# A change to a kernel

A Trainium2 kernel in Tile. Each change is traced through the code before it is run; then its result is given, and at the end why.

## The inputs

From the reference program:

~~~python
D_MODEL = 1024
BATCH = 1
SEQ = 2048
DEPTH = 1
N_MIXERS = 2
N_HEADS = 16
HEAD_DIM = D_MODEL // N_HEADS
KV_LATENT = D_MODEL // 4
IDX_HEADS = 8
IDX_DIM = 64
TOPK_MAX = 256
Q_BLOCK = 128
POOL_WINDOWS = (2, 4, 8, 16)
POOL_GROUPS = len(POOL_WINDOWS)
POOL_GROUP_DIM = D_MODEL // POOL_GROUPS
D_FF = -(-(8 * D_MODEL) // (3 * 256)) * 256
Q_COLS = N_HEADS * HEAD_DIM
QIDX_COLS = IDX_HEADS * IDX_DIM
A_IN_DIM = Q_COLS + KV_LATENT + QIDX_COLS + IDX_DIM + IDX_HEADS
N_A_LAYERS = (DEPTH + N_MIXERS - 1) // N_MIXERS
N_B_LAYERS = DEPTH // N_MIXERS
DEEPNORM_ALPHA = (2 * DEPTH) ** 0.25
DEEPNORM_BETA = (8 * DEPTH) ** -0.25
LN_EPS = 1e-5
RMS_EPS = 1e-6
kernel_name = 'hybrid_dsa_pool_deepnorm'
_drawn_inputs = setup_inputs
def setup_inputs(seed: int = 0) -> dict:
    key = jax.random.key(seed)
    ks = jax.random.split(key, 17)
    nrm = jax.random.normal
    f32 = jnp.float32
    d = D_MODEL
    return {
        'x': nrm(ks[0], (BATCH, SEQ, d), f32),
        'a_w_in': nrm(ks[1], (N_A_LAYERS, d, A_IN_DIM), f32) * d ** -0.5,
        'a_w_uk': nrm(ks[2], (N_A_LAYERS, N_HEADS, KV_LATENT, HEAD_DIM), f32) * KV_LATENT ** -0.5,
        'a_w_uv': nrm(ks[3], (N_A_LAYERS, N_HEADS, KV_LATENT, HEAD_DIM), f32) * KV_LATENT ** -0.5,
        'a_kv_norm_g': 1.0 + 0.02 * nrm(ks[4], (N_A_LAYERS, KV_LATENT), f32),
        'a_w_o': nrm(ks[5], (N_A_LAYERS, Q_COLS, d), f32) * (Q_COLS ** -0.5) * DEEPNORM_BETA,
        'b_w_in': nrm(ks[6], (N_B_LAYERS, d, d), f32) * d ** -0.5,
        'b_w_grp': nrm(ks[7], (N_B_LAYERS, POOL_GROUPS, POOL_GROUP_DIM, POOL_GROUP_DIM), f32) * POOL_GROUP_DIM ** -0.5,
        'b_scale': 1.0 + 0.1 * nrm(ks[8], (N_B_LAYERS, d), f32),
        'b_w_o': nrm(ks[9], (N_B_LAYERS, d, d), f32) * (d ** -0.5) * DEEPNORM_BETA,
        'f_w_gu': nrm(ks[10], (DEPTH, d, 2 * D_FF), f32) * d ** -0.5,
        'f_w_down': nrm(ks[11], (DEPTH, D_FF, d), f32) * (D_FF ** -0.5) * DEEPNORM_BETA,
        'ln_mix_g': 1.0 + 0.02 * nrm(ks[12], (DEPTH, d), f32),
        'ln_mix_b': 0.02 * nrm(ks[13], (DEPTH, d), f32),
        'ln_ffn_g': 1.0 + 0.02 * nrm(ks[14], (DEPTH, d), f32),
        'ln_ffn_b': 0.02 * nrm(ks[15], (DEPTH, d), f32),
    }
def setup_inputs(seed=0):
    import zlib
    import numpy as np
    out = dict(_drawn_inputs(seed))
    spreads = {}
    factors = {'a_kv_norm_g': 8.0,
     'ln_mix_g': 2.771,
     'ln_ffn_g': 8.252,
     'ln_ffn_b': 8.229,
     'ln_mix_b': 6.164}
    for name, (base, spread) in spreads.items():
        noise = np.random.default_rng([zlib.crc32(name.encode()), seed]).standard_normal(out[name].shape)
        drawn = base * np.exp(spread * noise) if base else spread * noise
        out[name] = jnp.asarray(drawn.astype(out[name].dtype))
    for name, factor in factors.items():
        out[name] = (out[name] * factor).astype(out[name].dtype)
    return out
~~~

## The kernel

This version passes the check below. Parts that the changes do not touch are left out, as marked.

~~~python
import itertools
import math
from contextlib import ExitStack
import numpy as np
import concourse.bass as bass
import concourse.tile as tile
from concourse import mybir
from concourse.masks import make_identity
F32 = mybir.dt.float32
F32R = mybir.dt.float32r
F16 = mybir.dt.float16
BF16 = mybir.dt.bfloat16
I32 = mybir.dt.int32
U16 = mybir.dt.uint16
AF = mybir.ActivationFunctionType
ALU = mybir.AluOpType
AX = mybir.AxisListType
PSUM = bass.MemoryType.PSUM
DRAM = bass.MemoryType.DRAM
P = 128
D = 1024
T = 2048
KT = D // P
H = 16
HD = 64
NPAIR = H // 2
C = 256
IH = 8
TOPK = 256
DFF = 2816
NFF = DFF // P
NB = T // P
QUART = 512
NQUART = T // QUART
BPQ = QUART // P
ALPHA = 2.0 ** 0.25
NEG = -1.0e30
OFF_Q, OFF_C, OFF_QI, OFF_KI, OFF_WI = 0, 1024, 1280, 1792, 1856
WCOLS = 1056
XB = 8
NHI, NLO = 2, 3
ORDER = "i0 w0 k0 h0 i1 k1 i2 k2 i3 k3 h3 h2 h1".split()
BITS = {0: [(2, 3)], 1: [(4, 5), (6, 7)], 2: [(8, 9), (10, 11)], 3: [(12, 13), (14, 15)]}
SIGNS = {0: [], 1: [], 2: [], 3: []}
def chunks(n):
    assert n <= 1024 and n != 640
    return [(0, n)] if n <= 512 else [(0, 512), (512, n - 512)]
def wide(n):
    if n == 640:
        c = 384
    elif n <= 1024:
        return [(0, n)]
    else:
        c = {1152: 768, 1280: 768, 1408: 896, 1536: 768, 1664: 768, 1792: 896}.get(n, 1024)
    return [(0, c), (c, n - c)]
def trunk(tc, x, w_in, w_uk, w_uv, kv_g, w_o, w_gu, w_down, lm_g, lm_b, lf_g, lf_b, out, stop=99):
    nc = tc.nc
    store = nc.scalar
    es = ExitStack()
    cst = es.enter_context(tc.tile_pool(name="cst", bufs=1))
    dram = es.enter_context(tc.tile_pool(name="dram", bufs=1, space=DRAM))
    class Banks:
        def __init__(self, name, **tags):
            self.tags = tags
            self.name = name
        def __enter__(self):
            self.cm = tc.tile_pool(name=self.name, bufs=1, space=PSUM, reuse_waits="tile")
            self.pool = self.cm.__enter__()
            return self
        def __exit__(self, *a):
            return self.cm.__exit__(*a)
        def __call__(self, tag):
            n, w = self.tags[tag]
            return self.pool.tile([P, 512 * w], F32, name=tag, tag=tag, bufs=n)
    ident = cst.tile([P, P], F32, name="ident")
    make_identity(nc, ident)
    phalf = cst.tile([P, 1], F32, name="phalf")
    nc.vector.memset(phalf, -0.5)
    one = cst.tile([P, 1], F32, name="one")
    nc.vector.memset(one, 1.0)
    qis = dram.tile([2, IH * HD, T], F32, name="qis")
    qs = dram.tile([NPAIR, 2, P, T], F32, name="qs")
    ks = dram.tile([NPAIR, 2, P, T], F32, name="ks")
    vs = dram.tile([T, D], F32, name="vs")
    os_ = dram.tile([NPAIR, P, T], F32, name="os_")
    hs = dram.tile([T, D], F32, name="hs")
    ht = [dram.tile([KT, P, QUART], F32, name=f"ht{q}") for q in range(NQUART)]
    gs = dram.tile([NFF, P, T], F32, name="gs")
    wkv = dram.tile([4, 2, P, D], F32, name="wkv")
    xs = dram.tile([NQUART, KT, 2, P, QUART], F32, name="xs")
    def f(ap):
        return ap.bitcast(F32)
    def split_lo(lo, src, hi, eng=None):
        (eng or nc.vector).tensor_tensor(out=lo, in0=src, in1=f(hi), op=ALU.subtract)
    def rsqrt_small(pool, var, eps, scale, tag):
        v, y, t, z = (pool.tile([P, 1], F32, name=tag + c, tag=tag + c, bufs=3) for c in "vytz")
        nc.vector.tensor_scalar(out=v, in0=var, scalar1=scale, scalar2=eps, op0=ALU.mult, op1=ALU.add)
        nc.gpsimd.tensor_tensor(out=y, in0=v, in1=phalf, op=ALU.pow)
        nc.vector.tensor_tensor(out=t, in0=y, in1=y, op=ALU.mult)
        nc.vector.tensor_tensor(out=t, in0=t, in1=v, op=ALU.mult)
        nc.vector.tensor_scalar(out=t, in0=t, scalar1=-0.5, scalar2=1.5, op0=ALU.mult, op1=ALU.add)
        nc.vector.tensor_tensor(out=z, in0=t, in1=y, op=ALU.mult)
        return z
    def wview(t, dims):
        n = int(np.prod(dims))
        pat = {2: "p (a b) -> p a b", 3: "p (a b c) -> p a b c"}[len(dims)]
        return t[:, :n].rearrange(pat, **dict(zip("abc", dims)))
    def load_split(pool, tag, dims, loads, nraw=2, nhi=NHI, nlo=NLO, cols=WCOLS):
        raw = pool.tile([P, cols], F32, name=tag + "raw", tag=tag + "raw", bufs=nraw)
        hi = pool.tile([P, cols], F32R, name=tag + "hi", tag=tag + "hi", bufs=nhi)
        lo = pool.tile([P, cols], F32R, name=tag + "lo", tag=tag + "lo", bufs=nlo)
        n = int(np.prod(dims))
        for fn, src in loads:
            nc.sync.dma_start(out=fn(wview(raw, dims)), in_=src)
        nc.gpsimd.tensor_scalar(out=hi[:, :n], in0=raw[:, :n], scalar1=1.0, scalar2=1.0, op0=ALU.mult, op1=ALU.mult)
        split_lo(lo[:, :n], raw[:, :n], hi[:, :n], nc.gpsimd)
        return wview(hi, dims), wview(lo, dims)
    def transposed(pool, bk, tag, src, t0, bufs, natbufs=2, nat=None, spill=None):
        his, los = [], []
        for kt in range(KT):
# ... lines 121 to 125 left out
            else:
                xt = pool.tile([P, BPQ, P], F32, name=tag + "n", tag=tag + "n", bufs=natbufs)
# ... lines 128 to 132 left out
            hi = pool.tile([P, QUART], F32R, name=tag + "h", tag=tag + "h", bufs=bufs)
            lo = pool.tile([P, QUART], F32R, name=tag + "l", tag=tag + "l", bufs=bufs)
# ... lines 135 to 142 left out
    def reloaded(pool, tag, src, bufs):
        his, los = [], []
        for kt in range(KT):
            hi = pool.tile([P, QUART], F32R, name=tag + "h", tag=tag + "h", bufs=bufs)
            lo = pool.tile([P, QUART], F32R, name=tag + "l", tag=tag + "l", bufs=bufs)
            nc.sync.dma_start(out=f(hi), in_=src[kt, 0])
            nc.sync.dma_start(out=f(lo), in_=src[kt, 1])
            his.append(hi)
            los.append(lo)
        return his, los
    def mm3(o, terms):
        n = len(terms)
        for i, (lh, ll, rh, rl) in enumerate(terms):
            nc.tensor.matmul(o, lhsT=lh, rhs=rh, start=(i == 0), stop=False)
            nc.tensor.matmul(o, lhsT=lh, rhs=rl, start=False, stop=False)
            nc.tensor.matmul(o, lhsT=ll, rhs=rh, start=False, stop=(i == n - 1))
    w3 = w_in.rearrange("(kt p) c -> p kt c", p=P)
    class at:
        def __init__(self, p):
            self.new = p
        def __enter__(self):
            self.p = tc.cur_priority
            tc.cur_priority = self.new
        def __exit__(self, *a):
            tc.cur_priority = self.p
    def later():
        return at(tc.cur_priority + 1000000)
    mark = {}
    def kv_weights():
        for i, w in enumerate((w_uk, w_uv)):
            u3 = w.rearrange("h (kt p) d -> p kt h d", p=P)
            for g in range(2):
                raw, hi, lo = S[7 + g][:, :D], S[9][:, :D].bitcast(F32R), S[10][:, :D].bitcast(F32R)
                for k in range(2):
                    nc.sync.dma_start(out=wview(raw, (2, 8, HD))[:, k], in_=u3[:, k, 8 * g:8 * g + 8, :])
                nc.scalar.copy(hi, raw)
                split_lo(lo, raw, hi)
                store.dma_start(out=wkv[2 * i + g, 0], in_=f(hi))
                store.dma_start(out=wkv[2 * i + g, 1], in_=f(lo))
    def kv_load(pp, i):
        hi = pp.tile([P, WCOLS], F32R, name="whi", tag="whi", bufs=NHI)
        lo = pp.tile([P, WCOLS], F32R, name="wlo", tag="wlo", bufs=NLO)
        nc.sync.dma_start(out=f(hi)[:, :D], in_=wkv[i, 0])
        nc.sync.dma_start(out=f(lo)[:, :D], in_=wkv[i, 1])
        return wview(hi, (2, 8, HD)), wview(lo, (2, 8, HD))
    def evac(pp, o, scale, dst, tok):
        raw = pp.tile([P, QUART], F32, name="evr", tag="evr", bufs=2)
        hi = pp.tile([P, QUART], F32R, name="evh", tag="evh", bufs=2)
        lo = pp.tile([P, QUART], F32R, name="evl", tag="evl", bufs=2)
        nc.scalar.activation(raw, o, AF.Copy, scale=scale)
        nc.scalar.copy(hi, raw)
        nc.gpsimd.tensor_tensor(out=lo, in0=raw, in1=f(hi), op=ALU.subtract)
        store.dma_start(out=dst[0, :, tok], in_=f(hi))
        store.dma_start(out=dst[1, :, tok], in_=f(lo))
    def proj_tile(pp, bk, xx, loads):
        xh, xl = xx
        wh, wl = load_split(pp, "w", (KT, P), loads)
        o = bk("mm")
        mm3(o, [(wh[:, k, :], wl[:, k, :], xh[k], xl[k]) for k in range(KT)])
        return o
    def index_part(pp, bk, st, t):
        t0 = t * QUART
# ... lines 205 to 211 left out
        kh = pp.tile([P, QUART], F32R, name="kh", tag="evh", bufs=2)
# ... lines 213 to 222 left out
        cth = pp.tile([P, 2, QUART], F32R, name="cth")
        ctl = pp.tile([P, 2, QUART], F32R, name="ctl")
        st["ct"] = cth, ctl
        for a in range(BPQ):
# ... lines 227 to 231 left out
            sq = pp.tile([P, C], F32, name="sq", tag="cn", bufs=2)
            ss = pp.tile([P, 1], F32, name="ss", tag="ss", bufs=4)
            nc.scalar.activation(sq, cb[:, :C], AF.Square, accum_out=ss)
            rs = rsqrt_small(pp, ss, 1e-6, 1.0 / C, "rms")
            cn = pp.tile([P, C], F32, name="cn", tag="cn", bufs=2)
# ... lines 237 to 244 left out
    def scores(pp, bk, st, b):
        q0 = b * P
        wi = st["wi"][b]
        for h in range(IH):
            if h % 4 == 0:
                qd = pp.tile([P, 2, 4, P], F32R, name="qd", tag="qd", bufs=2)
# ... lines 251 to 254 left out
            for (w0, wn) in wide((b + 1) * P):
# ... lines 256 to 259 left out
                rl = pp.tile([P, 1024], F32, name="rl", tag="rl", bufs=2)
# ... lines 261 to 267 left out
        nc.gpsimd.affine_select(out=dg, in_=dg, pattern=[[-1, P]], compare_op=ALU.is_ge, fill=NEG, base=0, channel_multiplier=1)
    def heads_part(pp, bk, st, t, xx):
        t0 = t * QUART
        tok = slice(t0, t0 + QUART)
        if xx is None:
            xx = reloaded(pp, "x", xs[t], XB)
        for j in range(NPAIR):
            o = proj_tile(pp, bk, xx, [(lambda v: v, w3[:, :, j * P:(j + 1) * P])])
            evac(pp, o, 0.125, qs[j], tok)
    def kv_part(pp, bk, st, t):
        t0 = t * QUART
# ... lines 279 to 287 left out
        for g in range(2):
            wh, wl = kv_load(pp, 2 + g)
            for a in range(BPQ):
# ... lines 291 to 293 left out
                ve = pp.tile([P, 512], F32, name="ve", tag="evl", bufs=2)
                nc.scalar.copy(ve, o)
                store.dma_start(out=vs[t0 + a * P:t0 + (a + 1) * P, g * 512:(g + 1) * 512], in_=ve)
    def small(tk, tag, dt=F32, m=1, bufs=2):
        return tk.tile([P, m], dt, name=tag, tag=tag, bufs=bufs)
    def col(t, i):
        return t[:, i:i + 1]
    def topk_bits(tk, grp):
        n = len(grp)
        u = []
        for b in grp:
            L = (b + 1) * P
            v = tk.tile([P, T], BF16, name="v16", tag="v16", bufs=4)
# ... lines 307 to 309 left out
        ft = tk.tile([P, T], F32, name="ft", tag="ft", bufs=1)
        def count(data, thr):
            for i, b in enumerate(grp):
                L = (b + 1) * P
                nc.vector.tensor_scalar(out=ft.bitcast(data[i].dtype)[:, :L], in0=data[i][:, :L], scalar1=col(thr, i), scalar2=None,
                                        op0=ALU.is_ge, op1=ALU.add, accum_out=col(cnt, i))
# ... lines 316 to 334 left out
        lo = []
        for i, b in enumerate(grp):
            L = (b + 1) * P
            nc.vector.tensor_scalar(out=ft[:, :L], in0=S[b], scalar1=col(basef, i), scalar2=col(topf, i), op0=ALU.max, op1=ALU.min)
            v = tk.tile([P, T], U16, name="u16", tag="v16", bufs=4)
# ... lines 340 to 351 left out
    def topk_signs(tk, b):
        L = (b + 1) * P
        ps_ = tk.tile([P, T], BF16, name="sj", tag="v16", bufs=4)
        sm, g = small(tk, "ssum", bufs=4), small(tk, "sg", I32, bufs=4)
        nf = small(tk, "nf", I32, bufs=4)
        def signs(bias):
            nc.scalar.activation(ps_[:, :L], S[b], AF.Sign, bias=bias, accum_out=sm)
# ... lines 359 to 367 left out
        ft = tk.tile([P, T], F32, name="ft", tag="ft", bufs=1)
        fb, sgn, lo, hi, lo2, thr = (small(tk, "t" + k, I32) for k in ("fb", "sgn", "lo", "hi", "lo2", "thr"))
# ... lines 370 to 385 left out
    def select(tk, b, thr, ft):
        L = (b + 1) * P
        nthr, sgn, neq, r = (small(tk, "s" + k) for k in ("nthr", "sgn", "neq", "r"))
        nc.vector.tensor_scalar(out=nthr, in0=thr, scalar1=-1.0, scalar2=None, op0=ALU.mult)
        s = tk.tile([P, T], BF16, name="s", tag="v16", bufs=4)
        u = tk.tile([P, T], BF16, name="u", tag="v16", bufs=4)
# ... lines 392 to 399 left out
    def attention(ap, bk, qlo, nk, nsm):
        part = max(w for b in range(qlo // P, nk // P) for _, w in wide((b + 1) * P))
        pcopy = nc.scalar.copy if nk < T else nc.any.tensor_copy
        for j in range(NPAIR):
            mark["pair"] = tc.cur_priority
            kk = []
            for e in range(2):
                kt_ = ap.tile([P, nk], F32R, name="kk", tag="kk", bufs=4)
# ... lines 408 to 410 left out
            vv = ap.tile([P, nk // P, P], F32, name="vv", tag="vv", bufs=2)
            nc.sync.dma_start(out=vv, in_=vs[0:nk, j * P:(j + 1) * P].rearrange("(a p) c -> p a c", p=P))
            for g in range((nk - qlo) // 256):
# ... lines 414 to 416 left out
                su = ap.tile([P, 2, 2, 2], F32, name="su", tag="su", bufs=2)
                rsum = ap.tile([P, 4], F32, name="rsum", tag="rsum", bufs=2)
                for e in range(2):
                    slope = float(np.float32(2.0 ** (-8.0 * (2 * j + e + 1) / H)))
                    qd = ap.tile([P, 2, 256], F32R, name="aqd", tag="aqd", bufs=4)
                    for r in range(2):
                        nc.sync.dma_start(out=f(qd)[r * HD:(r + 1) * HD], in_=qs[j, :, e * HD:(e + 1) * HD, q0:q0 + 256].rearrange("c d t -> d c t"))
                    for i in range(2):
                        b = b0 + i
                        L = (b + 1) * P
                        mx = ap.tile([P, 2], F32, name="mx", tag="mx", bufs=4)
                        nm = ap.tile([P, 1], F32, name="nm", tag="nm", bufs=4)
                        ws = wide(L)
                        pr[e, i] = []
                        for wi_, (w0, wn) in enumerate(ws):
                            bh = ap.tile([P, part], F32, name="bh", tag="bh", bufs=3)
                            nc.gpsimd.tensor_scalar(out=bh[:, :wn], in0=S[b][:, w0:w0 + wn], scalar1=slope, scalar2=1.0, op0=ALU.mult, op1=ALU.mult)
                            sm = ap.tile([P, part], F32, name="sm", tag="sm", bufs=nsm)
# ... lines 435 to 453 left out
                def prob(e, i, kb):
                    for (w0, wn, sm) in pr[e, i]:
                        if w0 <= kb * P < w0 + wn:
                            return sm[:, kb * P - w0:(kb + 1) * P - w0]
                ob = bk("oc")
                for kb2 in range(0, b0 + 2, 2):
                    for e in range(2):
                        tp = bk("tp")
                        last = kb2 == b0
                        for k in range(2):
                            for i in range(2):
                                if last and k == 1 and i == 0:
                                    continue
                                at = (k * 2 + i) * P
                                nc.tensor.transpose(tp[:, at:at + P], prob(e, i, kb2 + k), ident)
                        pt = ap.tile([P, 512], F32, name="pt", tag="pt", bufs=6)
                        if last:
                            pcopy(pt[:, 0:256], tp[:, 0:256])
                            pcopy(pt[:, 384:512], tp[:, 384:512])
                        else:
                            pcopy(pt, tp)
                        for k in range(2):
                            kb = kb2 + k
                            lo_ = P if (last and k == 1) else 0
                            nc.tensor.matmul(ob[e * HD:(e + 1) * HD, lo_:256], lhsT=vv[:, kb, e * HD:(e + 1) * HD],
                                             rhs=pt[:, k * 256 + lo_:(k + 1) * 256], start=(kb == 0), stop=(kb == b0 + 1))
                rb = bk("tp")
                for i in range(2):
                    rr = ap.tile([P, 2, HD], F32, name="rr", tag="rr", bufs=2)
                    nc.vector.tensor_copy(rr, rsum[:, 2 * i:2 * i + 2].rearrange("p (e o) -> p e o", o=1).broadcast_to([P, 2, HD]))
                    nc.tensor.transpose(rb[:, i * P:(i + 1) * P], rr.rearrange("p e d -> p (e d)"), ident)
                rt = ap.tile([P, 256], F32, name="rt", tag="rt", bufs=2)
                nc.scalar.copy(rt, rb[:, :256])
                of = ap.tile([P, 256], F32, name="of", tag="of", bufs=2)
                nc.vector.tensor_tensor(out=of, in0=ob[:, :256], in1=rt, op=ALU.mult)
                store.dma_start(out=os_[j, :, q0:q0 + 256], in_=of)
    def ln_consts(pool, g, b, tag):
        gt = pool.tile([P, D], F32, name=tag + "g")
        bt = pool.tile([P, D], F32, name=tag + "b")
        nc.sync.dma_start(out=gt, in_=g[0:1, :].broadcast_to([P, D]))
        nc.sync.dma_start(out=bt, in_=b[0:1, :].broadcast_to([P, D]))
        return gt, bt
    def layer_norm(pool, parts, gt, bt, tag):
        st = pool.tile([P, 2, 6], F32, name=tag + "st", tag=tag + "st", bufs=2)
        w = D // len(parts)
        for k in range(2):
            c = k * 512 % w
            nc.vector.bn_stats(st[:, k, :], parts[k * 512 // w][:, c:c + 512])
        mv = pool.tile([P, 2], F32, name=tag + "mv", tag=tag + "mv", bufs=2)
        nc.vector.bn_aggr(mv, st.rearrange("p a b -> p (a b)"))
        rs = rsqrt_small(pool, mv[:, 1:2], 1e-5, 1.0, tag)
        nmr = pool.tile([P, 1], F32, name=tag + "nm", tag=tag + "nm", bufs=2)
        nc.vector.scalar_tensor_tensor(nmr, mv[:, 0:1], -1.0, rs, op0=ALU.mult, op1=ALU.mult)
        for i, r in enumerate(parts):
            cs = slice(i * w, (i + 1) * w)
            nc.scalar.activation(r, r, AF.Identity, bias=nmr, scale=rs)
            nc.vector.tensor_tensor(out=r, in0=r, in1=gt[:, cs], op=ALU.mult)
            (nc.vector if i else nc.gpsimd).tensor_tensor(out=r, in0=r, in1=bt[:, cs], op=ALU.add)
    WOE = 3
    NOT = 4
    def out_proj(fe, wp, bk):
        w3 = w_o.rearrange("(kt p) c -> p kt c", p=P)
        wo = {}
        def weights(k):
            if k < WOE:
                hi, lo = ([fe.tile([P, 512], F32R, name=t, tag=t, bufs=NWP) for n in range(2)] for t in ("wh", "wl"))
                raw = [fe.tile([P, 512], F32, name="hx", tag=f"hx{n}0", bufs=4) for n in range(2)]
                for n in range(2):
                    nc.sync.dma_start(out=raw[n], in_=w3[:, k, n * 512:(n + 1) * 512])
            else:
                raw = wp.tile([P, D], F32, name="wor", tag="wor", bufs=2)
                hi = wp.tile([P, D], F32R, name=f"woh{k}")
                lo = wp.tile([P, D], F32R, name=f"wol{k}")
                nc.sync.dma_start(out=raw, in_=w3[:, k, :])
                raw, hi, lo = ([t[:, :512], t[:, 512:]] for t in (raw, hi, lo))
            for n in range(2):
                nc.scalar.copy(hi[n], raw[n])
                split_lo(lo[n], raw[n], hi[n])
                wo[k, n] = hi[n], lo[n]
        def load(b):
            rows = slice(b * P, (b + 1) * P)
            if b == 0:
                both = fe.tile([P, KT, 2 * P], F32, name="wr", tag="wr", bufs=1).bitcast(F32R)
                oh, ol = both[:, :, :P], both[:, :, P:]
            else:
                oh = wp.tile([P, NPAIR, P], F32R, name="oth", tag="oth", bufs=NOT)
                ol = wp.tile([P, NPAIR, P], F32R, name="otl", tag="otl", bufs=NOT)
            for k in range(2):
                raw = fe.tile([P, 4, P], F32, name="hx", tag=f"hx{k}1", bufs=2)
                ks_ = slice(4 * k, 4 * k + 4)
                nc.sync.dma_start(out=raw, in_=os_[ks_, :, rows].rearrange("j p t -> p j t"))
                nc.scalar.copy(oh[:, ks_], raw)
                split_lo(ol[:, ks_], raw, oh[:, ks_], nc.gpsimd)
            return oh, ol
        def norm(b, os2):
            rows = slice(b * P, (b + 1) * P)
            r = [fe.tile([P, 512], F32, name="r", tag="cc", bufs=NCC) for n in range(2)]
            for n in range(2):
                cs = slice(n * 512, (n + 1) * 512)
                nc.sync.dma_start(out=r[n], in_=x[rows, cs])
                nc.vector.scalar_tensor_tensor(r[n], r[n], ALPHA, os2[n], op0=ALU.mult, op1=ALU.add)
            layer_norm(fe, r, gt, bt, "l1")
            for n in range(2):
                store.dma_start(out=hs[rows, n * 512:(n + 1) * 512], in_=r[n])
            return r
        def turn(b, r):
            for n in range(2):
                rt = fe.tile([P, 4, P], F32, name="rt", tag=f"u{n + 2}", bufs=1)
                tp = bk("tp")
                for k in range(4):
                    nc.tensor.transpose(tp[:, k * P:(k + 1) * P], r[n][:, k * P:(k + 1) * P], ident)
                nc.scalar.copy(rt, tp.rearrange("p (k t) -> p k t", k=4))
                store.dma_start(out=ht[b // BPQ][4 * n:4 * n + 4, :, b % BPQ * P:(b % BPQ + 1) * P].rearrange("k p t -> p k t"), in_=rt)
        gt = None
# ... lines 568 to 596 left out
    def token_parts(fe, fp, half):
        parts = [[None] * 4 for _ in range(7)]
        def put(i, kt, src):
            pool = fe if i < 2 else fp
            hi = pool.tile([P, QUART], F32R, name=f"ch{i}", tag=f"ch{i}", bufs=4)
            lo = pool.tile([P, QUART], F32R, name=f"cl{i}", tag=f"cl{i}", bufs=4)
            nc.scalar.copy(hi, src)
            split_lo(lo, src, hi, nc.gpsimd if kt % 2 else nc.vector)
            parts[i][kt] = hi, lo
        def sub(o, a, b):
            nc.vector.tensor_tensor(out=o, in0=a, in1=b, op=ALU.subtract)
        xs_ = {}
        def load(k, n, kt):
            v = fe.tile([P, QUART], F32, name="hx", tag=f"hx{k}{n}", bufs=2 if n else 4)
            nc.sync.dma_start(out=v, in_=ht[2 * half + n][4 * k + kt])
            xs_[k, n, kt] = v
        for k in range(2):
            for kt in range(4):
                load(k, 0, kt)
                put(k, kt, xs_[k, 0, kt])
        yield parts
        for pair in ((0, 1), (2, 3)):
            for k in range(2):
                for kt in pair:
                    load(k, 1, kt)
            for kt in pair:
                sub(xs_[0, 0, kt], xs_[0, 1, kt], xs_[0, 0, kt])
                put(5, kt, xs_[0, 0, kt])
                sub(xs_[0, 0, kt], xs_[1, 1, kt], xs_[0, 0, kt])
                put(2, kt, xs_[0, 0, kt])
            for kt in pair:
                sub(xs_[0, 1, kt], xs_[1, 1, kt], xs_[0, 1, kt])
                put(3, kt, xs_[0, 1, kt])
                sub(xs_[1, 0, kt], xs_[0, 0, kt], xs_[1, 0, kt])
                put(4, kt, xs_[1, 0, kt])
                put(6, kt, xs_[1, 1, kt])
    def weight_parts(fe, rp, src):
        raw = rp.tile([P, KT, 2 * P], F32, name="wr", tag="wr", bufs=1)
        nc.sync.dma_start(out=raw, in_=src)
        a11, a12, a21, a22 = (raw[:, 4 * k:4 * k + 4, m * P:(m + 1) * P] for m in range(2) for k in range(2))
        s1, s2, s3 = (fe.tile([P, 4, P], F32, name=f"s{i}", tag=f"s{i}", bufs=1) for i in range(1, 4))
        s4 = s1
        def tt(o, a, b, op):
            nc.vector.tensor_tensor(out=o, in0=a, in1=b, op=op)
        out_ = []
        for i, v in enumerate((a11, a12, s2, s3, a22, s1, s4)):
            if i == 2:
                tt(s1, a21, a22, ALU.add)
                tt(s2, s1, a11, ALU.subtract)
            elif i == 3:
                tt(s3, a11, a21, ALU.subtract)
            elif i == 6:
                tt(s4, a12, s2, ALU.subtract)
            hi, lo = (fe.tile([P, 512], F32R, name=t, tag=t, bufs=NWP).rearrange("p (k c) -> p k c", k=4) for t in ("wh", "wl"))
            nc.scalar.copy(hi, v)
            split_lo(lo, v, hi, nc.gpsimd)
            out_.append((hi, lo))
        return out_
    def products(fe, fp, bk, wp_, hp, done, between):
        def prod(i):
            o = bk("mm")
            mm3(o, [(wp_[i][0][:, kt, :], wp_[i][1][:, kt, :], hp[i][kt][0], hp[i][kt][1]) for kt in range(4)])
            return o
        def tmp(tag, bufs):
            return fe.tile([P, QUART], F32, name=tag, tag=tag, bufs=bufs)
        def tt(o, a, b, op=ALU.add):
            nc.vector.tensor_tensor(out=o, in0=a, in1=b, op=op)
            return o
        u1 = tmp("u1", 1)
        nc.scalar.copy(u1, prod(0))
        done(0, 0, tt(tmp("cc", NCC), prod(1), u1))
        for _ in between:
            pass
        u2 = tt(tmp("u2", 1), prod(2), u1)
        u3 = tt(tmp("u3", 1), prod(3), u2)
        done(1, 0, tt(tmp("cc", NCC), u3, prod(4), ALU.subtract))
        p5 = prod(5)
        done(1, 1, tt(tmp("cc", NCC), p5, u3))
        u4 = tt(u2, p5, u2)
        done(0, 1, tt(tmp("cc", NCC), prod(6), u4))
    NWP = 7
    NCC = 6
    def gate_up(fe, fp, bk, before):
        g3 = w_gu.rearrange("(kt p) c -> p kt c", p=P)
        for half in range(2):
            t0 = half * (T // 2)
            more = token_parts(fe, fp, half)
            hp = next(more)
            if half == 0:
                more = itertools.chain(before, more)
            for q in range(NFF // 2):
                c0 = 2 * q * P
                sil = {}
                def gate(m, n, c):
                    nc.scalar.activation(c, c, AF.Silu)
                    sil[m, n] = c
                def up(m, n, c):
                    nc.vector.tensor_tensor(out=c, in0=c, in1=sil[m, n], op=ALU.mult)
                    store.dma_start(out=gs[2 * q + m, :, t0 + n * QUART:t0 + (n + 1) * QUART], in_=c)
                products(fe, fp, bk, weight_parts(fe, fe, g3[:, :, c0:c0 + 2 * P]), hp, gate, more)
                products(fe, fp, bk, weight_parts(fe, fp, g3[:, :, DFF + c0:DFF + c0 + 2 * P]), hp, up, more)
    NWDR = 3
    GROUPS = [[8, 8], [4, 4, 4, 2, 1, 1]]
    def down(dp, bk):
        gt, bt = ln_consts(dp, lf_g, lf_b, "lf")
        ya = [dp.tile([P, 512], F32, name=f"ya{b}") for b in range(NB)]
        for n in range(2):
            cs = slice(n * 512, (n + 1) * 512)
            wd = []
            b0 = 0
            for gi, nb in enumerate(GROUPS[n]):
                nt = nb * P
                jn = {8: 1, 4: 2, 2: 2, 1: 2}[nb]
                os__ = [bk("mm" if i < 6 else "tp") for i in range(nb)]
                for j0 in range(0, NFF, jn):
                    if gi == 0:
                        for j in range(j0, j0 + jn):
                            wh = dp.tile([P, 512], F32R, name="wdh", tag="wdh", bufs=24)
                            wl = dp.tile([P, 512], F32R, name="wdl", tag="wdl", bufs=24)
                            wr = dp.tile([P, 512], F32, name="wdr", tag="wdr", bufs=NWDR)
                            nc.sync.dma_start(out=wr, in_=w_down[j * P:(j + 1) * P, cs])
                            nc.gpsimd.tensor_scalar(out=wh, in0=wr, scalar1=1.0, scalar2=1.0, op0=ALU.mult, op1=ALU.mult)
                            split_lo(wl, wr, wh, nc.gpsimd)
                            wd.append((wh, wl))
                    gh = dp.tile([P, T // 2], F32R, name="gh", tag="gh", bufs=3)
                    gl = dp.tile([P, T // 2], F32R, name="gl", tag="gl", bufs=3)
                    gr = dp.tile([P, T // 2], F32, name="gr", tag="gr", bufs=2)
                    v = lambda t_: t_[:, :jn * nt].rearrange("p (j t) -> p j t", j=jn)
                    nc.sync.dma_start(out=v(gr), in_=gs[j0:j0 + jn, :, b0 * P:b0 * P + nt].rearrange("j p t -> p j t"))
                    nc.scalar.copy(gh[:, :jn * nt], gr[:, :jn * nt])
                    split_lo(gl[:, :jn * nt], gr[:, :jn * nt], gh[:, :jn * nt])
                    for jj in range(jn):
                        j = j0 + jj
                        wh, wl = wd[j]
                        for i, o in enumerate(os__):
                            at = slice(jj * nt + i * P, jj * nt + (i + 1) * P)
                            nc.tensor.matmul(o, lhsT=gh[:, at], rhs=wh, start=(j == 0), stop=False)
                            nc.tensor.matmul(o, lhsT=gh[:, at], rhs=wl, start=False, stop=False)
                            nc.tensor.matmul(o, lhsT=gl[:, at], rhs=wh, start=False, stop=(j == NFF - 1))
                for i, o in enumerate(os__):
                    b = b0 + i
                    rows = slice(b * P, (b + 1) * P)
                    r = ya[b] if n == 0 else dp.tile([P, 512], F32, name="yb", tag="yb", bufs=3)
                    nc.sync.dma_start(out=r, in_=hs[rows, cs])
                    nc.vector.scalar_tensor_tensor(r, r, ALPHA, o, op0=ALU.mult, op1=ALU.add)
                    if n == 1:
                        layer_norm(dp, [ya[b], r], gt, bt, "l2")
                        store.dma_start(out=out[rows, 0:512], in_=ya[b])
                        store.dma_start(out=out[rows, 512:D], in_=r)
                b0 += nb
    with tc.tile_pool(name="sbp", bufs=1, reuse_waits="tile") as sbp:
        S = {b: sbp.tile([P, (b + 1) * P], F32, name=f"S{b}") for b in range(8, 12)}
        kd = sbp.tile([P, T], F16, name="kd")
        S.update({b: sbp.tile([P, (b + 1) * P], F32, name=f"S{b}") for b in range(12, NB)})
        with later():
            kdi = S[NB - 5].bitcast(I32)
            for k in range(2):
                nc.gpsimd.iota(kdi[:, :T // 2], pattern=[[1, T // 2]], base=k * T // 2 - (T - P), channel_multiplier=-1)
                nc.vector.tensor_copy(kd[:, k * T // 2:(k + 1) * T // 2], kdi[:, :T // 2])
        with tc.tile_pool(name="tk", bufs=1, reuse_waits="tile") as tk:
            with tc.tile_pool(name="s0p", bufs=1, reuse_waits="tile") as s0p:
                S.update({b: s0p.tile([P, (b + 1) * P], F32, name=f"S{b}") for b in range(8)})
                with later():
                    for b in range(2):
                        o0 = T - P - b * P
                        L = (b + 1) * P
                        nc.vector.tensor_copy(S[b], kd[:, o0:o0 + L])
                        dg = S[b][:, b * P:L]
                        nc.gpsimd.affine_select(out=dg, in_=dg, pattern=[[-1, P]], compare_op=ALU.is_ge, fill=NEG, base=0, channel_multiplier=1)
                with tc.tile_pool(name="pp", bufs=1, reuse_waits="tile") as pp, Banks("psp", mm=(2, 1), sc=(2, 2), tp=(2, 1)) as bk:
                    st = {"gb": pp.tile([P, C], F32, name="gb"), "kst": pp.tile([P, T], F32R, name="kst"),
                          "wi": [pp.tile([P, IH], F32, name=f"wi{b}") for b in range(NB)]}
                    nc.sync.dma_start(out=st["gb"], in_=kv_g[0:1, :].broadcast_to([P, C]))
                    done = {}
                    for what, t in ((o[0], int(o[1])) for o in ORDER):
                        if what == "i":
                            done[t] = index_part(pp, bk, st, t)
                            for b in range(max(2, t * BPQ), (t + 1) * BPQ):
                                scores(pp, bk, st, b)
                            with later():
                                for grp in BITS[t]:
                                    topk_bits(tk, grp)
# ... lines 779 to 782 left out
                        elif what == "k":
                            kv_part(pp, bk, st, t)
                        else:
                            heads_part(pp, bk, st, t, done[t] if t in (0, 3) else None)
                if stop > 1:
                    with tc.tile_pool(name="ap0", bufs=1, reuse_waits="tile") as ap, Banks("psa", mm=(2, 2), tp=(3, 1), oc=(1, 1)) as bk:
                        attention(ap, bk, 0, 1024, 10)
            if stop > 2:
                with tc.tile_pool(name="ap1", bufs=1, reuse_waits="tile") as ap, Banks("psb", mm=(2, 2), tp=(3, 1), oc=(1, 1)) as bk:
                    attention(ap, bk, 1024, 1536, 12)
        if stop > 3:
            with tc.tile_pool(name="ap2", bufs=1, reuse_waits="tile") as ap, Banks("psc", mm=(2, 2), tp=(3, 1), oc=(1, 1)) as bk:
                attention(ap, bk, 1536, 2048, 14)
    if stop > 4:
        with Banks("psf", mm=(6, 1), tp=(2, 1)) as bk:
            with tc.tile_pool(name="fe", bufs=1, reuse_waits="tile") as fe:
                with tc.tile_pool(name="wp", bufs=1, reuse_waits="tile") as wp:
                    wo_ = out_proj(fe, wp, bk)
                    next(wo_)
                if stop > 5:
                    with tc.tile_pool(name="fp", bufs=1, reuse_waits="tile") as fp:
                        gate_up(fe, fp, bk, wo_)
            if stop > 6:
                with tc.tile_pool(name="dp", bufs=1, reuse_waits="tile") as dp:
                    down(dp, bk)
    es.close()
_INS = ['x', 'a_w_in', 'a_w_uk', 'a_w_uv', 'a_kv_norm_g', 'a_w_o', 'f_w_gu', 'f_w_down', 'ln_mix_g', 'ln_mix_b', 'ln_ffn_g', 'ln_ffn_b']
def program(stop=99):
    import concourse.bacc as bacc
    nc = bacc.Bacc("TRN2", target_bir_lowering=False, num_devices=1)
    shapes = dict(x=(T, D), a_w_in=(D, 1864), a_w_uk=(H, C, HD), a_w_uv=(H, C, HD), a_kv_norm_g=(1, C), a_w_o=(D, D),
                  f_w_gu=(D, 2 * DFF), f_w_down=(DFF, D), ln_mix_g=(1, D), ln_mix_b=(1, D), ln_ffn_g=(1, D), ln_ffn_b=(1, D))
    aps = [nc.dram_tensor("in_" + k, shapes[k], F32, kind="ExternalInput").ap() for k in _INS]
    out = nc.dram_tensor("out_0", (T, D), F32, kind="ExternalOutput").ap()
    with tile.TileContext(nc, schedule_with_timeline_sim=True) as tc:
        trunk(tc, *aps, out, stop=stop)
    return nc, shapes
def kernel(**inputs):
    from concourse.bass_utils import run_bass_kernel_spmd
    nc, shapes = program()
    arrays = {"in_" + k: np.ascontiguousarray(inputs[k]).reshape(shapes[k]) for k in _INS}
    r = run_bass_kernel_spmd(nc, [arrays], core_ids=[0])
    return r.results[0]["out_0"].reshape(1, T, D)
~~~

## The check

Each version is built for the chip and then run in the instruction-level simulator with its race detector on. The run must end, and the outputs must be finite and agree with the reference within bounds. A version can fail by a data race, a semaphore race, a deadlock, NaN or inf, wrong values, a read of memory that it has not written, or a refusal by the build. The simulator fills memory that was never written with NaN and refuses most reads of bytes that still belong to an earlier tile. Tile gives a tile its slot at its first write; tiles of one tag take their slots in the order in which the code first writes them, while other ready work may be reordered; a deadlock over slots is found when the kernel is built.

## Change 1, to the kernel above

~~~diff
--- before.py
+++ after.py
@@ -85,7 +85,7 @@
     os_ = dram.tile([NPAIR, P, T], F32, name="os_")
     hs = dram.tile([T, D], F32, name="hs")
     ht = [dram.tile([KT, P, QUART], F32, name=f"ht{q}") for q in range(NQUART)]
-    gs = dram.tile([NFF, P, T], F32, name="gs")
+    gs = [dram.tile([NFF // 2, P, T // 2], F32, name=f"gs{i}") for i in range(7)]
     wkv = dram.tile([4, 2, P, D], F32, name="wkv")
     xs = dram.tile([NQUART, KT, 2, P, QUART], F32, name="xs")
     def f(ap):
@@ -517,16 +517,13 @@
         def weights(k):
             if k < WOE:
                 hi, lo = ([fe.tile([P, 512], F32R, name=t, tag=t, bufs=NWP) for n in range(2)] for t in ("wh", "wl"))
-                raw = [fe.tile([P, 512], F32, name="hx", tag=f"hx{n}0", bufs=4) for n in range(2)]
-                for n in range(2):
-                    nc.sync.dma_start(out=raw[n], in_=w3[:, k, n * 512:(n + 1) * 512])
             else:
-                raw = wp.tile([P, D], F32, name="wor", tag="wor", bufs=2)
                 hi = wp.tile([P, D], F32R, name=f"woh{k}")
                 lo = wp.tile([P, D], F32R, name=f"wol{k}")
-                nc.sync.dma_start(out=raw, in_=w3[:, k, :])
-                raw, hi, lo = ([t[:, :512], t[:, 512:]] for t in (raw, hi, lo))
+                hi, lo = ([t[:, :512], t[:, 512:]] for t in (hi, lo))
+            raw = [fe.tile([P, 512], F32, name="hx", tag=f"hx{n}0", bufs=4) for n in range(2)]
             for n in range(2):
+                nc.sync.dma_start(out=raw[n], in_=w3[:, k, n * 512:(n + 1) * 512])
                 nc.scalar.copy(hi[n], raw[n])
                 split_lo(lo[n], raw[n], hi[n])
                 wo[k, n] = hi[n], lo[n]
@@ -675,75 +672,163 @@
         u4 = tt(u2, p5, u2)
         done(0, 1, tt(tmp("cc", NCC), prod(6), u4))
     NWP = 7
-    NCC = 6
+    NCC = 7
     def gate_up(fe, fp, bk, before):
         g3 = w_gu.rearrange("(kt p) c -> p kt c", p=P)
         for half in range(2):
-            t0 = half * (T // 2)
             more = token_parts(fe, fp, half)
             hp = next(more)
             if half == 0:
                 more = itertools.chain(before, more)
             for q in range(NFF // 2):
                 c0 = 2 * q * P
-                sil = {}
+                sil, g = {}, {}
                 def gate(m, n, c):
                     nc.scalar.activation(c, c, AF.Silu)
                     sil[m, n] = c
                 def up(m, n, c):
                     nc.vector.tensor_tensor(out=c, in0=c, in1=sil[m, n], op=ALU.mult)
-                    store.dma_start(out=gs[2 * q + m, :, t0 + n * QUART:t0 + (n + 1) * QUART], in_=c)
+                    g[m, n] = c
+                def keep(i, c):
+                    store.dma_start(out=gs[i][q, :, half * QUART:(half + 1) * QUART], in_=c)
                 products(fe, fp, bk, weight_parts(fe, fe, g3[:, :, c0:c0 + 2 * P]), hp, gate, more)
                 products(fe, fp, bk, weight_parts(fe, fp, g3[:, :, DFF + c0:DFF + c0 + 2 * P]), hp, up, more)
-    NWDR = 3
-    GROUPS = [[8, 8], [4, 4, 4, 2, 1, 1]]
-    def down(dp, bk):
+                s1, s2, s4 = (fe.tile([P, QUART], F32, name="cc", tag="cc", bufs=NCC) for _ in range(3))
+                for i, c in ((0, g[0, 0]), (1, g[1, 0]), (3, g[1, 1])):
+                    keep(i, c)
+                for i, o, a, b, op in ((4, s1, g[0, 1], g[1, 1], ALU.add), (6, g[0, 1], g[0, 0], g[0, 1], ALU.subtract),
+                                       (5, s2, s1, g[0, 0], ALU.subtract), (2, s4, g[1, 0], s2, ALU.subtract)):
+                    nc.gpsimd.tensor_tensor(out=o, in0=a, in1=b, op=op)
+                    keep(i, o)
+    LAST = [4, 2, 1, 1]
+    def down(fe, dp, bk):
+        NK = NFF // 2
+        NT = NB // 2
         gt, bt = ln_consts(dp, lf_g, lf_b, "lf")
-        ya = [dp.tile([P, 512], F32, name=f"ya{b}") for b in range(NB)]
-        for n in range(2):
-            cs = slice(n * 512, (n + 1) * 512)
-            wd = []
-            b0 = 0
-            for gi, nb in enumerate(GROUPS[n]):
-                nt = nb * P
-                jn = {8: 1, 4: 2, 2: 2, 1: 2}[nb]
-                os__ = [bk("mm" if i < 6 else "tp") for i in range(nb)]
-                for j0 in range(0, NFF, jn):
-                    if gi == 0:
-                        for j in range(j0, j0 + jn):
-                            wh = dp.tile([P, 512], F32R, name="wdh", tag="wdh", bufs=24)
-                            wl = dp.tile([P, 512], F32R, name="wdl", tag="wdl", bufs=24)
-                            wr = dp.tile([P, 512], F32, name="wdr", tag="wdr", bufs=NWDR)
-                            nc.sync.dma_start(out=wr, in_=w_down[j * P:(j + 1) * P, cs])
-                            nc.gpsimd.tensor_scalar(out=wh, in0=wr, scalar1=1.0, scalar2=1.0, op0=ALU.mult, op1=ALU.mult)
-                            split_lo(wl, wr, wh, nc.gpsimd)
-                            wd.append((wh, wl))
-                    gh = dp.tile([P, T // 2], F32R, name="gh", tag="gh", bufs=3)
-                    gl = dp.tile([P, T // 2], F32R, name="gl", tag="gl", bufs=3)
-                    gr = dp.tile([P, T // 2], F32, name="gr", tag="gr", bufs=2)
-                    v = lambda t_: t_[:, :jn * nt].rearrange("p (j t) -> p j t", j=jn)
-                    nc.sync.dma_start(out=v(gr), in_=gs[j0:j0 + jn, :, b0 * P:b0 * P + nt].rearrange("j p t -> p j t"))
-                    nc.scalar.copy(gh[:, :jn * nt], gr[:, :jn * nt])
-                    split_lo(gl[:, :jn * nt], gr[:, :jn * nt], gh[:, :jn * nt])
-                    for jj in range(jn):
-                        j = j0 + jj
-                        wh, wl = wd[j]
-                        for i, o in enumerate(os__):
-                            at = slice(jj * nt + i * P, jj * nt + (i + 1) * P)
-                            nc.tensor.matmul(o, lhsT=gh[:, at], rhs=wh, start=(j == 0), stop=False)
-                            nc.tensor.matmul(o, lhsT=gh[:, at], rhs=wl, start=False, stop=False)
-                            nc.tensor.matmul(o, lhsT=gl[:, at], rhs=wh, start=False, stop=(j == NFF - 1))
-                for i, o in enumerate(os__):
-                    b = b0 + i
-                    rows = slice(b * P, (b + 1) * P)
-                    r = ya[b] if n == 0 else dp.tile([P, 512], F32, name="yb", tag="yb", bufs=3)
-                    nc.sync.dma_start(out=r, in_=hs[rows, cs])
-                    nc.vector.scalar_tensor_tensor(r, r, ALPHA, o, op0=ALU.mult, op1=ALU.add)
-                    if n == 1:
-                        layer_norm(dp, [ya[b], r], gt, bt, "l2")
-                        store.dma_start(out=out[rows, 0:512], in_=ya[b])
-                        store.dma_start(out=out[rows, 512:D], in_=r)
-                b0 += nb
+        tag_u3 = ["s1", "s2", "s3", "u1", "u2", "u3"]
+        t1, b22 = {}, {}
+        def tile_(tag, bufs, dt=F32):
+            return fe.tile([P, 512], dt, name=tag, tag=tag, bufs=bufs)
+        def tt(o, a, b, op, eng=nc.vector):
+            eng.tensor_tensor(out=o, in0=a, in1=b, op=op)
+            return o
+        def quadrant(o, k, m, n):
+            nc.sync.dma_start(out=o, in_=w_down[(2 * k + m) * P:(2 * k + m + 1) * P, n * 512:(n + 1) * 512])
+            return o
+        def weights(i, k):
+            if i == 0:
+                return quadrant(tile_("hx01", 2), k, 0, 0)
+            if i == 1:
+                return quadrant(tile_("hx11", 2), k, 1, 0)
+            if i == 5:
+                b11, b12 = quadrant(tile_("hx01", 2), k, 0, 0), quadrant(tile_("hx11", 2), k, 0, 1)
+                b22[k] = quadrant(dp.tile([P, 512], F32, name=f"b22{k}"), k, 1, 1)
+                t1[k] = tt(dp.tile([P, 512], F32, name=f"t1{k}", tag=f"t1{k}"), b12, b11, ALU.subtract)
+                return tt(b12, b22[k], t1[k], ALU.subtract)
+            if i == 6:
+                b12 = quadrant(tile_("hx01", 2), k, 0, 1)
+                return tt(b12, b22[k], b12, ALU.subtract)
+            if i == 4:
+                return t1[k]
+            if i == 3:
+                b21, t2 = quadrant(tile_("hx01", 2), k, 1, 0), tt(tile_("hx11", 2), b22[k], t1[k], ALU.subtract)
+                return tt(t2, t2, b21, ALU.subtract)
+            return b22[k]
+        def split_weights(i, k):
+            w = weights(i, k)
+            if i == 2:
+                hi = dp.tile([P, 512], F32R, name=f"t1{k}", tag=f"t1{k}")
+                lo = tile_("wl", NWP, F32R) if k < NWP else tile_("wh", NWP, F32R)
+            else:
+                hi, lo = tile_("wh", NWP, F32R), tile_("wl", NWP, F32R)
+            nc.scalar.copy(hi, w)
+            split_lo(lo, w, hi, nc.gpsimd)
+            return hi, lo
+        def tokens(s, load):
+            raw = tile_(f"hx{s}0", 4)
+            hi, lo = tile_(f"ch{s}", 4, F32R), tile_(f"cl{s}", 4, F32R)
+            load(raw)
+            nc.scalar.copy(hi, raw)
+            split_lo(lo, raw, hi)
+            return hi, lo
+        def mm(o, g, w, start, stop):
+            nc.tensor.matmul(o, lhsT=g[0], rhs=w[0], start=start, stop=False)
+            nc.tensor.matmul(o, lhsT=g[0], rhs=w[1], start=False, stop=False)
+            nc.tensor.matmul(o, lhsT=g[1], rhs=w[0], start=False, stop=stop)
+        def banks(n):
+            return [bk("mm" if i < 6 else "tp") for i in range(n)]
+        def product(i):
+            os2 = banks(NT)
+            for k in range(NK):
+                w = split_weights(i, k)
+                for s in range(2):
+                    hi, lo = tokens(s, lambda raw: nc.sync.dma_start(out=raw, in_=gs[i][k, :, s * 512:(s + 1) * 512]))
+                    for c in range(4):
+                        cs = slice(c * P, (c + 1) * P)
+                        mm(os2[4 * s + c], (hi[:, cs], lo[:, cs]), w, k == 0, k == NK - 1)
+            return os2
+        def rows(half, i):
+            b = i + (i // BPQ + half) * BPQ
+            return slice(b * P, (b + 1) * P)
+        def residual(o, half, i, n):
+            r = dp.tile([P, 512], F32, name="hr", tag="hr", bufs=2)
+            nc.sync.dma_start(out=r, in_=hs[rows(half, i), n * 512:(n + 1) * 512])
+            nc.vector.scalar_tensor_tensor(o, r, ALPHA, o, op0=ALU.mult, op1=ALU.add)
+        def finish(half, i, y0, y1):
+            layer_norm(dp, [y0, y1], gt, bt, "l2")
+            for n, y in enumerate((y0, y1)):
+                store.dma_start(out=out[rows(half, i), n * 512:(n + 1) * 512], in_=y)
+        p = product(0)
+        u = [dp.tile([P, 512], F32, name=f"du{i}") for i in range(NT)]
+        for i in range(NT):
+            nc.scalar.copy(u[i], p[i])
+        p = product(1)
+        c11 = [tt(tile_("cc", NCC) if i < NCC else dp.tile([P, 512], F32, name=f"dc{i}"), p[i], u[i], ALU.add) for i in range(NT)]
+        for i in range(NT):
+            residual(c11[i], 0, i, 0)
+        p = product(5)
+        for i in range(NT):
+            tt(u[i], p[i], u[i], ALU.add)
+        p = product(6)
+        c21 = [tt(tile_(tag_u3[i], 1) if i < 6 else dp.tile([P, 512], F32, name=f"dv{i}"), p[i], u[i], ALU.add) for i in range(NT)]
+        p = product(4)
+        c22 = fe.tile([P, KT, 2 * P], F32, name="wr", tag="wr", bufs=1).rearrange("p (i k) c -> p i (k c)", i=4)
+        c22 = [c22[:, i] for i in range(4)] + [dp.tile([P, 512], F32, name=f"dw{i}") for i in range(4)]
+        for i in range(NT):
+            nc.scalar.copy(c22[i], p[i])
+            tt(u[i], p[i], u[i], ALU.add)
+        for i in range(NT):
+            tt(c22[i], c22[i], c21[i], ALU.add, nc.gpsimd)
+            residual(c22[i], 1, i, 1)
+            residual(c21[i], 1, i, 0)
+            residual(u[i], 0, i, 1)
+        p = product(3)
+        for i in range(NT):
+            tt(c21[i], c21[i], p[i], ALU.subtract)
+        for i in range(NT):
+            finish(1, i, c21[i], c22[i])
+        w = []
+        i0 = 0
+        for nb in LAST:
+            p = banks(nb)
+            jn = 4 // nb
+            for k0 in range(0, NK, jn):
+                if nb == LAST[0]:
+                    w.append(split_weights(2, k0))
+                kn = min(jn, NK - k0)
+                def load(raw):
+                    nc.sync.dma_start(out=raw[:, :kn * nb * P].rearrange("p (k t) -> p k t", k=kn),
+                                      in_=gs[2][k0:k0 + kn, :, i0 * P:(i0 + nb) * P].rearrange("k p t -> p k t"))
+                hi, lo = tokens(k0 // jn % 2, load)
+                for k in range(k0, k0 + kn):
+                    for c in range(nb):
+                        cs = slice(((k - k0) * nb + c) * P, ((k - k0) * nb + c + 1) * P)
+                        mm(p[c], (hi[:, cs], lo[:, cs]), w[k], k == 0, k == NK - 1)
+            for c in range(nb):
+                i = i0 + c
+                tt(u[i], p[c], u[i], ALU.add)
+                finish(0, i, c11[i], u[i])
+            i0 += nb
     with tc.tile_pool(name="sbp", bufs=1, reuse_waits="tile") as sbp:
         S = {b: sbp.tile([P, (b + 1) * P], F32, name=f"S{b}") for b in range(8, 12)}
         kd = sbp.tile([P, T], F16, name="kd")
@@ -802,9 +887,9 @@
                 if stop > 5:
                     with tc.tile_pool(name="fp", bufs=1, reuse_waits="tile") as fp:
                         gate_up(fe, fp, bk, wo_)
-            if stop > 6:
-                with tc.tile_pool(name="dp", bufs=1, reuse_waits="tile") as dp:
-                    down(dp, bk)
+                if stop > 6:
+                    with tc.tile_pool(name="dp", bufs=1, reuse_waits="tile") as dp:
+                        down(fe, dp, bk)
     es.close()
 _INS = ['x', 'a_w_in', 'a_w_uk', 'a_w_uv', 'a_kv_norm_g', 'a_w_o', 'f_w_gu', 'f_w_down', 'ln_mix_g', 'ln_mix_b', 'ln_ffn_g', 'ln_ffn_b']
 def program(stop=99):
~~~

### Trace

1. Hunks in order.
- `gs` becomes seven DRAM tiles of [11, 128, 1024].
- `out_proj.weights`: `raw` always comes from `fe` tags `hx00`/`hx10` (bufs 4); `wor` goes.
- `NCC` 6 to 7 (tag `cc` in `fe`).
- `gate_up`: keeps four `g[m, n]`, forms s1, s2, s4 in three more `cc` tiles, stores seven parts.
- `down` is rewritten as seven products, using `fe` tags `hx*`, `ch0/1`, `cl0/1`, `wh`, `wl`, `cc`, `s1..s3`, `u1..u3`, `wr`, new `dp` tiles, and PSUM `mm` (6) and `tp` (2).
- `dp` now opens inside `fe`.

2. `weights(k)`: each `raw[n]` is loaded, copied, split and dead within trip n; four slots suffice. The caller, lines 568 to 596, is left out.

3. `cc` slots in `gate_up`, one q trip. Gate writes four tiles, order (0,0), (1,0), (1,1), (0,1), all held as `sil`. Up writes tiles 5, 6, 7; each `up` reads its `sil` for the last time. Tile 8, `g[0,1]`, needs a slot: `sil[0,0]` died at tile 5. Then four `g` are live, and s1, s2, s4 make seven, equal to NCC. Next trip's gate tiles wait on GpSimd ops and stores that need nothing later. The `norm` tiles from `before` also use `cc` during q=0; one more slot only eases that.

4. In-place order. s1 = g01 + g11 is traced before `g[0,1]` is overwritten with g00 − g01; Tile tracks that WAR. s2 = s1 − g00, s4 = g10 − s2. All operands are SBUF fp32, legal on GpSimd. Coverage: `gs[i][q, :, half*512:...]` for q 0..10, half 0..1 fills every element of all seven tiles.

5. Algebra. `g[m, n]` has m as ff chunk 2q+m and n as token quarter 2·half+n, so A11=g00, A12=g10, A21=g01, A22=g11. gs4 = A21+A22 = S1; gs5 = S1−A11 = S2; gs6 = A11−A21 = S3; gs2 = A12−S2 = S4; gs3 = A22. Weights: `quadrant(k, m, n)` is B(m+1)(n+1). T1 = B12−B11; i=5 gives T2 = B22−T1; i=6 gives T3 = B22−B12; i=3 gives T4 = T2−B21; i=2 gives B22. Products: P1=A11B11, P2=A12B21, P6=S2T2, P7=S3T3, P5=S1T1, P4=A22T4, P3=S4B22. C11=P1+P2; u=P1+P6; c21=u+P7; c22=P5+c21; u+=P5, later +P3 gives C12; c21−P4 gives C21. These are Winograd's identities. `c22 += c21` is traced before `residual(c21[i], 1, i, 0)`, so c22 sees c21 without the residual.

6. Rows. `rows(half, i)`: i=0, half 0 gives b=0; i=4 gives 4+4=8; i=7 gives 11; half 1: i=0 gives 4, i=7 gives 7+8=15. In `gs`, columns 0..511 pair quarters 0 and 1, columns 512..1023 quarters 2 and 3. So n=0 is blocks 0–3 and 8–11, n=1 is 4–7 and 12–15, matching. `finish(0, i, c11, u)` and `finish(1, i, c21, c22)` carry residual columns n=0 and n=1 in that order; all 16 blocks are stored.

7. PSUM. `banks(8)` takes six `mm` and two `tp`, one bank each, with `start` at k=0. The next product's first matmul waits for evacuation of the old tile. Could evacuation wait on it? c11 needs seven `cc` slots, free after `gate_up`'s stores, plus `dc7`. c21 takes `s1..s3`, `u1..u3` (one slot each, 2 KiB, same size as earlier tiles, dead after `gate_up`) plus `dv6`, `dv7`. `wr` in `fe` was last read by the final gate `weight_parts`. No cycle forms. `nc.scalar.copy(c22[i], p[i])` and `tt(u[i], p[i], u[i])` read one bank from two engines; the Trainium skill, PSUM, states that read against read collides. Both go through tile `p[i]`, and Tile serializes same-bank pairs of two engines within a tensor. Each vector op has one PSUM input.

8. `wr` view: [128, 8, 256] as `p (i k) c -> p i (k c)` with i=4 gives k=2, stride 256, c=256, contiguous 512. Four views plus `dw0..3` make eight.

9. Weight slots in the tail. `LAST[0]`=4, jn=1: `split_weights(2, k0)` for k 0..10, all held to the end. `lo` takes `wl` for k 0..6 (seven slots) and `wh` for k 7..10 (four of seven). `hi` takes tag `t1{k}`, one slot, whose earlier tile was last read in `product(3)` by `tt(tile_("hx11", 2), b22[k], t1[k], ...)`. The tags `t10`..`t110` are distinct. Only the first group has nb==4, so `w` has 11 entries. In `product(4)` `w` is `t1[k]` copied into `wh`/`wl`, with no aliasing.

10. Tail loads: are unwritten bytes read? `tokens` copies the whole `raw`, [128, 512]: `nc.scalar.copy(hi, raw)` and `split_lo(lo, raw, hi)`. `load` writes `raw[:, :kn * nb * P]`.
- nb=4, jn=1: kn=1, 512 columns every trip, i0=0.
- nb=2, jn=2, i0=4: k0=0..8 give kn=2, 512 columns. k0=10 gives kn=min(2,1)=1, so 256 columns.
- nb=1, jn=4: k0=0, 4 give 512; k0=8 gives kn=3, 384 columns.
At nb=2, k0=10, s = 5 % 2 = 1, `raw` is a new tile of tag `hx10`. Columns 256..511 are not written under this tile; the slot held an earlier `hx10` tile. The copy reads all 512. The old code sliced `gr[:, :jn * nt]`; the new helper has no slice. The matmuls use only columns below 256, so values would be right, but the simulator refuses a read of bytes still belonging to an earlier tile. This happens on every schedule.

11. Space in the `down` phase, per partition. `dp`: gt, bt 8 KiB; b22 22; t1 22; du 16; dc7 2; dv 4; dw 8; hr 4; total 86 KiB plus small norm tiles. `fe`: wh/wl 28; hx 8+8+4+4=24; wr 8; cc 14; u 6; s 6; ch/cl for i<2 32; total 118, plus norm tiles and whatever the omitted lines place there (`gt`, `bt`, up to 8 KiB if in `fe`). In bytes: 88,064 + 120,832 = 208,896, plus `ident` 512, against about 212,992. In `gate_up`, `fp` holds 5×16 + 8 = 88 KiB beside the earlier 116 KiB `fe`; now 118+88 = 206 KiB = 210,944 bytes plus 512, roughly 1.5 KiB spare before the small tiles. The omitted lines prevent an exact total; the printed tiles fit.

12. Weighing. Slots, algebra and row mapping close. Space is tight in both phases but not shown to overflow; a build refusal would come first and remains possible. The certain fault is the full-width `nc.scalar.copy(hi, raw)` after the 256-column load at nb=2, k0=10. The forecast is a refused read of bytes that belong to an earlier tile.

Verdict before the run: it reads memory that it has not written, or goes out of bounds (chance of passing: 8 in 100).

### Result

The version read memory that it had not written, or went out of bounds.

~~~text
RuntimeError: Attempt to read data for sbuf tensor hx10_31166 (id: 6082) accessed memory that's potentially conflicting with
  - hx10_30886 (line 711, 
~~~

## Trying a fix

Step 10 found this fault. `hx10_31166` fits the `raw` that it names, under tag `hx10`; `hx10_30886`, to which line 711 belongs, is an earlier tile of that tag, and the message is cut there. The 384-column load into `hx00` needs the same bound, so `tokens` takes the width.

~~~diff
--- before.py
+++ after.py
@@ -745,10 +745,10 @@
             split_lo(lo, w, hi, nc.gpsimd)
             return hi, lo
-        def tokens(s, load):
+        def tokens(s, load, n=512):
             raw = tile_(f"hx{s}0", 4)
             hi, lo = tile_(f"ch{s}", 4, F32R), tile_(f"cl{s}", 4, F32R)
             load(raw)
-            nc.scalar.copy(hi, raw)
-            split_lo(lo, raw, hi)
+            nc.scalar.copy(hi[:, :n], raw[:, :n])
+            split_lo(lo[:, :n], raw[:, :n], hi[:, :n])
             return hi, lo
         def mm(o, g, w, start, stop):
@@ -820,5 +820,5 @@
                     nc.sync.dma_start(out=raw[:, :kn * nb * P].rearrange("p (k t) -> p k t", k=kn),
                                       in_=gs[2][k0:k0 + kn, :, i0 * P:(i0 + nb) * P].rearrange("k p t -> p k t"))
-                hi, lo = tokens(k0 // jn % 2, load)
+                hi, lo = tokens(k0 // jn % 2, load, kn * nb * P)
                 for k in range(k0, k0 + kn):
                     for c in range(nb):
~~~

Every tail load now writes exactly the columns that the copy and the split read: 512, 256 or 384. The matmuls stop at `kn * nb * P`, so they never reach the unwritten rest of `hi` and `lo`. No tile, tag or slot count changes, and the build already succeeded. What remains is a value fault or rounding outside the bounds, which the refused read could have hidden; the identities and row mapping make that unlikely. Chance of passing: 88 in 100.

The patched version passed the check.

The run confirms that the bounded copy and split remove the refused read and that the seven products give values within bounds; the patched version was not run on a chip. The refused read could also have hidden a race in the instructions after it; the passing run, with the race detector on, reported none. The patch cures the fault and gives up nothing: no overlap, tile or part of the change. The 384-column load occurs twice, as `LAST` has nb = 1 twice, and both trips get the bound. No run tested the bound there alone.

## Why change 1 failed

The deciding rule is the simulator's, given under "The check": most reads of bytes that still belong to an earlier tile are refused, and this copy's was, although the stale values are not used later. Before the change, load, copy and split all used `:jn * nt`, and `jn` of 1 or 2 divides NFF = 22, so no trip was short.

By the code only the checker objects: `cs` ends at `kn * nb * P`, so no matmul reads the stale columns (chip not run).

The trace in hindsight. Step 10 decided it, with the right cause, tag and trip. The result settles the space doubt of steps 11 and 12: the kernel built and ran, so the tiles fit and no slot cycle exists. Step 11's total and step 3's remark on the `norm` tiles from `before` rested on left-out lines. The second short load listed in step 10 (384 columns at nb = 1) is covered by the same `n` in the patched version. The pass also bears out the algebra of step 5 and the row mapping of step 6.

To carry over. When a helper that copies or splits a whole tile is called from a loop whose last trip loads fewer columns (`kn = min(jn, NK - k0)`), compare the width written with the width read on that last trip.
